# A change to a kernel

A Trainium2 kernel in Tile for eight cores. Each change is traced through the code before it is run; then its result is given, and at the end why.

## The inputs

From the reference program:

~~~python
D_MODEL = 1024
BATCH = 1
SEQ = 256
DEPTH = 2
N_A_LAYERS = DEPTH // 2
N_B_LAYERS = DEPTH - N_A_LAYERS
EPS = 1e-6
GLA_HEADS = 4
GLA_QK_TOT = D_MODEL // 2
GLA_V_TOT = D_MODEL
GLA_DK = GLA_QK_TOT // GLA_HEADS
GLA_DV = GLA_V_TOT // GLA_HEADS
GLA_GATE_RANK = 16
GLA_TAU = 16.0
GLA_CHUNK = 64
GLA_SPLITS = [GLA_QK_TOT, 2 * GLA_QK_TOT, 2 * GLA_QK_TOT + GLA_V_TOT, 2 * GLA_QK_TOT + 2 * GLA_V_TOT]
GLA_IN_TOT = 2 * GLA_QK_TOT + 2 * GLA_V_TOT + GLA_GATE_RANK
FOX_HD = 64
FOX_HEADS = D_MODEL // FOX_HD
FOX_BLOCK = 128
KV_SPLITS = [D_MODEL, 2 * D_MODEL]
KV_TOT = 2 * D_MODEL + FOX_HEADS
PEER_HEADS = 8
PEER_KEYS = 128
PEER_N = PEER_KEYS * PEER_KEYS
PEER_TOPK = 16
PEER_DHALF = 128
PEER_DQ = 2 * PEER_DHALF
PEER_CHUNK = 128
kernel_name = "yoco_gla_fox_peer_hybrid"
_drawn_inputs = setup_float32
def setup_float32(seed: int = 0) -> dict:
    key = jax.random.key(0)
    ks = jax.random.split(key, 20)
    f32 = jnp.float32
    D = D_MODEL
    nrm = lambda k, shp, sc: jax.random.normal(k, shp, f32) * sc
    return {
        'x': nrm(ks[0], (BATCH, SEQ, D), 1.0),
        'norm_mix': 1.0 + nrm(ks[1], (DEPTH, D), 0.02),
        'norm_ffn': 1.0 + nrm(ks[2], (DEPTH, D), 0.02),
        'gla_w_in': nrm(ks[3], (N_A_LAYERS, D, GLA_IN_TOT), D ** -0.5),
        'gla_w_g2': nrm(ks[4], (N_A_LAYERS, GLA_GATE_RANK, GLA_QK_TOT), GLA_GATE_RANK ** -0.5),
        'gla_b_g': nrm(ks[5], (N_A_LAYERS, GLA_QK_TOT), 0.5),
        'gla_norm_o': 1.0 + nrm(ks[6], (N_A_LAYERS, GLA_V_TOT), 0.02),
        'gla_w_o': nrm(ks[7], (N_A_LAYERS, GLA_V_TOT, D), 0.5 * GLA_V_TOT ** -0.5),
        'kv_norm': 1.0 + nrm(ks[8], (D,), 0.02),
        'kv_w': nrm(ks[9], (D, KV_TOT), D ** -0.5),
        'fox_b_f': jax.random.uniform(ks[10], (FOX_HEADS,), f32, 1.0, 4.0),
        'fox_w_q': nrm(ks[11], (N_B_LAYERS, D, D), D ** -0.5),
        'fox_w_o': nrm(ks[12], (N_B_LAYERS, D, D), 0.5 * D ** -0.5),
        'peer_w_q': nrm(ks[13], (DEPTH, D, PEER_HEADS * PEER_DQ), D ** -0.5),
        'peer_sub_keys': nrm(ks[14], (DEPTH, PEER_HEADS, 2, PEER_KEYS, PEER_DHALF), PEER_DHALF ** -0.5),
        'peer_u': nrm(ks[15], (DEPTH, PEER_N, D), D ** -0.5),
        'peer_v': nrm(ks[16], (DEPTH, PEER_N, D), PEER_HEADS ** -0.5),
        'norm_final': 1.0 + nrm(ks[17], (D,), 0.02),
    }
def setup_float32(seed=0):
    import zlib
    import numpy as np
    out = dict(_drawn_inputs(seed))
    spreads = {}
    factors = {'kv_norm': 4.488, 'norm_final': 2.874}
    for name, (base, spread) in spreads.items():
        noise = np.random.default_rng([zlib.crc32(name.encode()), seed]).standard_normal(out[name].shape)
        drawn = base * np.exp(spread * noise) if base else spread * noise
        out[name] = __import__('jax').numpy.asarray(drawn.astype(out[name].dtype))
    for name, factor in factors.items():
        out[name] = (out[name] * factor).astype(out[name].dtype)
    return out
def setup_inputs():
    return {k: jnp.asarray(v).astype(jnp.bfloat16) for k, v in setup_float32(0).items()}
~~~

## The kernel

This version passes the check below.

~~~python
from contextlib import ExitStack
from concourse import mybir
import concourse.bass as bass
BF = mybir.dt.bfloat16
F32 = mybir.dt.float32
HF = mybir.dt.float16
I32 = mybir.dt.int32
ALU = mybir.AluOpType
AF = mybir.ActivationFunctionType
AX = mybir.AxisListType
GROUP = [list(range(8))]
SP = ("core_a", "core_b", "hbm")
HEAD = ("core_a", "core_b")
EPS = 1e-6
LOGEXP = "natural_log_exp_and_others"
GELU = "gelu_and_others"
DEPTH = 3
def input_shard_spec():
    return {
        "peer_u": (None, SP, None),
        "peer_v": (None, SP, None),
        "peer_w_q": (None, None, SP),
        "peer_sub_keys": (None, SP, None, None, None),
        "gla_w_g2": (None, None, HEAD),
        "gla_b_g": (None, HEAD),
        "gla_norm_o": (None, SP),
        "gla_w_o": (None, None, SP),
        "fox_w_o": (None, None, SP),
        "fox_w_q": (None, None, SP),
        "fox_b_f": (SP,),
    }
class Kernel:
    def __init__(self, tc, ins, out, ctx):
        self.tc, self.nc, self.ins, self.out = tc, tc.nc, ins, out
        self.cst = ctx.enter_context(tc.sbuf_pool(name="cst", bufs=1))
        self.wts = ctx.enter_context(tc.sbuf_pool(name="wts", bufs=1))
        self.act = ctx.enter_context(tc.sbuf_pool(name="act", bufs=1))
        self.ps = ctx.enter_context(tc.psum_pool(name="ps", bufs=1))
        self.bulk = []
        self.res, self.ht, self.w, self.gr, self.bs, self.rb, self.rc, self.rx, self.og = {}, {}, {}, {}, {}, {}, {}, {}, {}
    def bank(self, name):
        return self.ps.tile([128, 512], F32, name=name, tag="bank", bufs=6)
    def tbank(self, name, dt=HF):
        return self.ps.tile([128, 1024], dt, name=name, tag="tbank", bufs=2)
    def sb(self, shape, dt, name, tag=None, bufs=None):
        return self.act.tile(shape, dt, name=name, tag=tag or name, bufs=bufs)
    def t5(self, name, shape=None, dt=F32):
        return self.sb(shape or [128, 128], dt, name, tag="t5", bufs=16)
    def exchange(self, out, in_, **kw):
        with self.tc.collective(replica_groups=GROUP, shared_outs=[out], sems=1) as cc:
            inc = cc.remote_dma_broadcast_einops(out, in_, remote_sem=cc.sems[0], **kw)
            cc.wait_inc(cc.sems[0], inc, acquire=[out])
    def gather(self, name, src, tag, bufs):
        full = self.sb([128, 8, 128], HF, name, tag=tag, bufs=bufs)
        self.exchange(full[:], src, repeat="R p f -> S p R f")
        return full
    def setup(self):
        nc, cst = self.nc, self.cst
        g = nc.gpsimd
        self.ident = cst.tile([128, 128], BF, name="ident")
        g.memset(self.ident[:], 1.0)
        g.affine_select(out=self.ident[:], in_=self.ident[:], pattern=[[-1, 128]], compare_op=ALU.is_equal, fill=0.0, base=0, channel_multiplier=1)
        self.ident16 = cst.tile([128, 128], HF, name="ident16")
        nc.vector.tensor_copy(self.ident16[:], self.ident[:])
        self.identf = cst.tile([128, 128], F32, name="identf")
        nc.vector.tensor_copy(self.identf[:], self.ident[:])
        self.ones16 = cst.tile([128, 128], HF, name="ones16")
        nc.vector.memset(self.ones16[:], 1.0)
        self.onesb = cst.tile([128, 1], BF, name="onesb")
        nc.vector.memset(self.onesb[:], 1.0 / 1024)
        self.onesf = cst.tile([128, 128], F32, name="onesf")
        nc.vector.memset(self.onesf[:], 1.0)
        self.mhalf = cst.tile([128, 1], F32, name="mhalf")
        nc.vector.memset(self.mhalf[:], -0.5)
        self.eps = cst.tile([128, 1], F32, name="eps")
        nc.vector.memset(self.eps[:], EPS)
        self.m01 = cst.tile([128, 128], BF, name="m01")
        g.memset(self.m01[:], 1.0)
        g.affine_select(out=self.m01[:], in_=self.m01[:], pattern=[[1, 128]], compare_op=ALU.is_ge, fill=0.0, base=0, channel_multiplier=-1)
        self.mneg = cst.tile([128, 128], BF, name="mneg")
        g.memset(self.mneg[:], 0.0)
        g.affine_select(out=self.mneg[:], in_=self.mneg[:], pattern=[[-1, 128]], compare_op=ALU.is_ge, fill=-1e30, base=0, channel_multiplier=1)
        self.iota_i = cst.tile([128, 256], I32, name="iota_i")
        g.iota(self.iota_i[:], pattern=[[0, 2], [1, 128]], base=0, channel_multiplier=0)
        self.iota_b = cst.tile([128, 128, 8], HF, name="iota_b")
        g.iota(self.iota_b[:], pattern=[[1, 128], [0, 8]], base=0, channel_multiplier=0, allow_small_or_imprecise_dtypes=True)
        self.sel = cst.tile([2, 2, 128], BF, name="sel")
        g.memset(self.sel[:], 1.0)
        g.affine_select(out=self.sel[:], in_=self.sel[:], pattern=[[-1, 2], [0, 128]], compare_op=ALU.is_equal, fill=0.0, base=0, channel_multiplier=1)
    def load(self, shape, src, name, pool=None, eng=None, tag=None, bufs=None):
        t = (pool or self.wts).tile(shape, BF, name=name, tag=tag or name, bufs=bufs)
        self.pace((eng or self.nc.sync).dma_start(out=t[:], in_=src))
        return t
    def pace(self, dma):
        if len(self.bulk) >= DEPTH and self.paced:
            self.tc.add_manual_dep(dma.ins, self.bulk[-DEPTH].ins.name, mybir.DependencyInfo(mybir.DependencyClass.Sync, mybir.DependencyReason.DATA), reason="pace")
        self.bulk.append(dma)
    def kp(self, ap):
        return ap.rearrange("(k p) e -> p k e", p=128)
    def load_first(self):
        nc, ins = self.nc, self.ins
        self.paced = False
        xr = ins["x"][0].rearrange("(t p) d -> p t d", p=128)
        self.x = [self.load([128, 1024], xr[:, t, :], f"x{t}", pool=self.act, tag="big2", bufs=8) for t in range(2)]
        nr = self.cst.tile([43, 128], BF, name="nrow")
        for lo, n, src in ((0, 16, ins["norm_mix"].rearrange("l (k p) -> (l k) p", p=128)), (16, 16, ins["norm_ffn"].rearrange("l (k p) -> (l k) p", p=128)),
                           (32, 8, ins["kv_norm"].rearrange("(k p) -> k p", p=128)), (40, 1, ins["gla_b_g"][:, :]), (41, 1, ins["gla_norm_o"][:, :])):
            nc.scalar.dma_start(out=nr[lo:lo + n, :], in_=src)
        self.nrow = nr
        pid = nc.sync.partition_id()
        self.pid = pid
        hd = pid // 2
        w = ins["gla_w_in"][0]
        self.wl = self.load([128, 8, 16], self.kp(w[:, 3072:3088]), "wl")
        self.wg2 = self.load([16, 128], ins["gla_w_g2"][0], "wg2", eng=nc.scalar)
        self.wk = self.load([128, 8, 128], self.kp(w[:, bass.ds(hd * 128 + 512, 128)]), "wk")
        self.wq = self.load([128, 8, 128], self.kp(w[:, bass.ds(hd * 128, 128)]), "wq")
        self.wv = self.wts.tile([128, 8, 2, 128], BF, name="wv")
        self.pace(nc.sync.dma_start(out=self.wv[:, :, 0, :], in_=self.kp(w[:, bass.ds(pid * 128 + 1024, 128)])))
        self.pace(nc.sync.dma_start(out=self.wv[:, :, 1, :], in_=self.kp(w[:, bass.ds(hd * 512 + 1152 - pid * 128, 128)])))
        self.wr = self.load([128, 8, 128], self.kp(w[:, bass.ds(pid * 128 + 2048, 128)]), "wr")
        self.paced = True
        self.u, self.v, self.wpq, self.sk, self.kt, self.wq16 = {}, {}, {}, {}, {}, {}
        self.u[0], self.v[0] = [], []
        self.load_u(0, range(2))
        self.xsl = self.load([128, 2, 128], xr[:, :, bass.ds(pid * 128, 128)], "xsl", pool=self.act)
        self.wo = {0: self.load([128, 8, 128], self.kp(ins["gla_w_o"][0]), "wo0")}
        self.load_u(0, range(2, 4))
        self.load_route(0)
        self.load_u(0, range(4, 8))
        self.load_v(0)
    def load_second(self):
        nc, ins, pid = self.nc, self.ins, self.pid
        kv = ins["kv_w"]
        self.u[1], self.v[1] = [], []
        self.ff = self.load([128, 8, 2], self.kp(kv[:, bass.ds(pid * 2 + 2048, 2)]), "ff")
        self.fk = self.load([128, 8, 128], self.kp(kv[:, bass.ds(pid * 128, 128)]), "fk", tag="wk")
        self.fq = self.load([128, 8, 128], self.kp(ins["fox_w_q"][0]), "fq", tag="wq")
        self.fv = self.load([128, 8, 128], self.kp(kv[:, bass.ds(pid * 128 + 1024, 128)]), "fv", tag="wr")
        bf = self.cst.tile([2, 1], BF, name="bf")
        nc.sync.dma_start(out=bf[:], in_=ins["fox_b_f"].rearrange("(e o) -> e o", o=1))
        self.bff = self.cst.tile([2, 1], F32, name="bff")
        nc.vector.tensor_copy(self.bff[:], bf[:])
        self.wo[1] = self.load([128, 8, 128], self.kp(ins["fox_w_o"][0]), "wo1", tag="wo0")
        self.gfin = self.cst.tile([128, 1024], BF, name="gfin")
        self.pace(nc.sync.dma_start(out=self.gfin[:], in_=ins["norm_final"][:].partition_broadcast(128)))
        self.load_u(1, range(4))
        self.load_route(1)
    def load_u(self, layer, which):
        u = self.ins["peer_u"][layer].rearrange("(i p) d -> p i d", p=128)
        self.u[layer] += [self.load([128, 2, 1024], u[:, 2 * i:2 * i + 2, :], f"u{layer}_{i}", tag="u", bufs=4) for i in which]
    def load_v(self, layer):
        v = self.ins["peer_v"][layer].rearrange("(i p) d -> p i d", p=128)
        self.v[layer] = [self.load([128, 2, 1024], v[:, 2 * i:2 * i + 2, :], f"v{layer}_{i}", tag="v", bufs=8) for i in range(8)]
    def load_route(self, layer):
        self.wpq[layer] = self.load([128, 8, 256], self.kp(self.ins["peer_w_q"][layer]), f"wpq{layer}", tag="wpq", bufs=1)
        self.sk[layer] = self.load([128, 2, 128], self.ins["peer_sub_keys"][layer, 0].rearrange("c n d -> n c d"), f"sk{layer}", tag="sk", bufs=2)
    def prep_norms(self):
        tb = self.tbank("tnv", BF)
        self.nc.tensor.transpose(tb[:, 0:42], self.nrow[0:42, :], self.ident[0:42, 0:42])
        self.nv = self.cst.tile([128, 42], BF, name="nv")
        self.nvf = self.cst.tile([128, 42], F32, name="nvf")
        self.nc.vector.tensor_copy(self.nvf[:], tb[:, 0:42])
        self.nc.vector.tensor_copy(self.nv[:], tb[:, 0:42])
    def fold(self, w, gi):
        n = w.shape[2]
        out = w[:].bitcast(HF)
        self.nc.gpsimd.tensor_tensor(out, w[:], self.nv[:, gi:gi + 8].unsqueeze(2).to_broadcast([128, 8, n]), ALU.mult)
        return out
    def prep_u(self, layer, gi):
        nc = self.nc
        ut = self.wts.tile([128, 8, 2048], HF, name=f"ut{layer}", tag="ut")
        self.ut = ut
        for q in range(2):
            for k in range(8):
                tb = self.tbank(f"tu{layer}_{q}_{k}", BF)
                for e in range(8):
                    i = 8 * q + e
                    nc.tensor.transpose(tb[:, 128 * e:128 * e + 128], self.u[layer][i // 2][:, i % 2, 128 * k:128 * k + 128], self.ident[:])
                dst, g = ut[:, k, 1024 * q:1024 * q + 1024], self.nvf[:, gi + k:gi + k + 1]
                if k in (1, 3, 6):
                    nc.scalar.activation(dst, tb[:], AF.Copy, scale=g)
                else:
                    nc.vector.tensor_scalar(dst, tb[:], g, None, ALU.mult)
                yield
    def u_groups(self, n):
        for _ in range(n):
            next(self.ugen, None)
    def fold_act(self, w, gi):
        out = w[:].bitcast(HF)
        for k in range(8):
            self.nc.scalar.activation(out[:, k, :], w[:, k, :], AF.Copy, scale=self.nvf[:, gi + k:gi + k + 1])
        return out
    def prep_keys(self, layer):
        nc = self.nc
        tb = self.tbank(f"tk{layer}", BF)
        for c in range(2):
            nc.tensor.transpose(tb[:, 128 * c:128 * c + 128], self.sk[layer][:, c, :], self.ident[:])
        kt = self.sb([128, 2, 128], BF, f"kt{layer}", tag="kt", bufs=2)
        nc.vector.tensor_copy(kt[:].rearrange("p c n -> p (c n)"), tb[:, 0:256])
        self.kt[layer] = kt
    def proj(self, ps, w, h):
        for k in range(8):
            self.nc.tensor.matmul(ps, lhsT=w(k), rhs=h[:, k, :], start=k == 0, stop=k == 7)
    def stats(self, ht, name, key):
        nc = self.nc
        sq = self.sb([128, 8, 128], BF, "sq" + name, tag="big2", bufs=8)
        nc.scalar.activation(sq[:], ht[:], AF.Square)
        pn = self.bank("pn" + name)
        for k in range(8):
            nc.tensor.matmul(pn[:, 128:129], lhsT=sq[:, k, :], rhs=self.onesb[:], start=k == 0, stop=k == 7)
        v = self.sb([128, 1], F32, "rv" + name, tag="rv", bufs=2)
        rc = self.sb([128, 1], F32, "rc" + name, tag="rc", bufs=4)
        nc.scalar.activation(v[:], pn[:, 128:129], AF.Identity, bias=self.eps[:])
        nc.gpsimd.tensor_tensor(rc[:], v[:], self.mhalf[:], ALU.pow)
        self.rc[key] = rc
        yield
        dg = self.sb([128, 128], HF, "dg" + name, tag="dg", bufs=2)
        nc.vector.tensor_scalar(dg[:], self.ident16[:], rc[:], None, ALU.mult)
        nc.tensor.matmul(pn[:, 0:128], lhsT=self.ones16[:], rhs=dg[:], start=True, stop=True)
        rb = self.sb([128, 128], HF, "rb" + name, tag="rb", bufs=3)
        nc.scalar.activation(rb[:], pn[:, 0:128], AF.Copy)
        self.rb[key] = rb
        yield
    def input_norm(self):
        nc = self.nc
        ss = self.sb([128, 2], F32, "ss_x")
        junk = [self.sb([128, 1024], BF, f"junk{t}", tag="big2", bufs=8) for t in range(2)]
        nc.scalar.activation(junk[0][:], self.x[0][:], AF.Square, scale=1.0 / 32, accum_out=ss[:, 0:1])
        nc.vector.scalar_tensor_tensor(junk[1][:], self.x[1][:], 1.0 / 1024, self.x[1][:], ALU.mult, ALU.mult, accum_out=ss[:, 1:2])
        rs = self.sb([128, 2], F32, "rs_x")
        nc.scalar.activation(rs[:], ss[:], AF.Ln, bias=self.eps[:])
        nc.scalar.activation(rs[:], rs[:], AF.Exp, scale=-0.5)
        xs, tb, hns = [], [], []
        for t in range(2):
            xs.append(self.sb([128, 1024], HF, f"xs{t}", tag="big2", bufs=8))
            nc.vector.tensor_scalar(xs[t][:], self.x[t][:], rs[:, t:t + 1], None, ALU.mult)
            tb.append(self.tbank(f"tx{t}"))
            for k in range(8):
                nc.tensor.transpose(tb[t][:, 128 * k:128 * k + 128], xs[t][:, 128 * k:128 * k + 128], self.ident16[:])
        g = self.nv[:, 0:8].unsqueeze(2).to_broadcast([128, 8, 128])
        for t in range(2):
            hn = self.sb([128, 8, 128], HF, f"hn0_{t}", tag="big2", bufs=8)
            tv = tb[t][:].rearrange("p (k t) -> p k t", k=8)
            nc.vector.tensor_tensor(hn[:, 0:5, :], tv[:, 0:5, :], g[:, 0:5, :], ALU.mult)
            for k in range(5, 8):
                nc.scalar.activation(hn[:, k, :], tv[:, k, :], AF.Copy, scale=self.nvf[:, k:k + 1])
            hns.append(hn)
        return hns
    def input_res(self):
        nc = self.nc
        tb = self.tbank("txs", BF)
        for t in range(2):
            nc.tensor.transpose(tb[:, 128 * t:128 * t + 128], self.xsl[:, t, :], self.ident[:])
            self.res[t] = self.sb([128, 128], F32, f"res0_{t}", tag="res", bufs=4)
            nc.vector.tensor_copy(self.res[t][:], tb[:, 128 * t:128 * t + 128])
    def gla(self, hns):
        nc = self.nc
        V, S, PE = nc.vector, nc.scalar, nc.tensor
        R2 = range(2)
        bg, go = self.nvf[:, 40:41], self.nvf[:, 41:42]
        sc = 128.0 ** -0.5
        pz = [self.bank(f"pz{h}") for h in R2]
        pk = [self.bank(f"pk{h}") for h in R2]
        gl = [self.sb([16, 128], HF, f"gl{h}") for h in R2]
        az, mz, c, dm, em, ep, eo, kd, qd, xo, rm, sr = [[self.t5(f"{x}{h}") for h in R2] for x in ("az", "mz", "cum", "dm", "em", "ep", "eo", "kd", "qd", "xo", "rm", "sr")]
        vb = [self.sb([128, 256], HF, f"vb{h}") for h in R2]
        at = [self.sb([128, 2, 128], HF, f"at{h}") for h in R2]
        for h in R2:
            self.proj(pz[h][0:16, 256:384], lambda k: self.wl[:, k, :], hns[h])
            V.tensor_copy(gl[h][:], pz[h][0:16, 256:384])
        for h in R2:
            PE.matmul(pz[h][:, 0:128], lhsT=self.wg2[:], rhs=gl[h][:], start=True, stop=True)
            V.tensor_scalar(mz[h][:], pz[h][:, 0:128], bg, 0.0, ALU.add, ALU.min)
            S.activation(az[h][:], pz[h][:, 0:128], AF.Abs, bias=bg)
            S.activation(az[h][:], az[h][:], AF.Exp, scale=-1.0)
            S.activation(az[h][:], az[h][:], AF.Ln, bias=1.0)
        for h in R2:
            self.proj(pk[h][:, 0:128], lambda k: self.wk[:, k, :], hns[h])
        for h in R2:
            self.proj(pk[h][:, 128:256], lambda k: self.wq[:, k, :], hns[h])
        for h in R2:
            V.tensor_tensor_scan(c[h][:], mz[h][:], az[h][:], 0.0, ALU.add, ALU.subtract)
            V.tensor_scalar(dm[h][:], c[h][:], c[h][:, 63:64], 640.0, ALU.subtract, ALU.min)
            V.tensor_scalar(dm[h][:], dm[h][:], -640.0, None, ALU.max)
            S.activation(em[h][:], dm[h][:], AF.Exp, scale=-1.0 / 16)
            S.activation(ep[h][:], dm[h][:], AF.Exp, scale=1.0 / 16)
            if h == 0:
                cb = self.sb([128, 1], F32, "cb")
                V.tensor_scalar(cb[:], c[0][:, 127:128], 1.0 / 16, None, ALU.mult)
                S.activation(eo[0][:], c[0][:], AF.Exp, scale=-1.0 / 16, bias=cb[:])
            else:
                S.activation(eo[1][:], c[1][:], AF.Exp, scale=1.0 / 16)
        for h in R2:
            for k in range(8):
                PE.matmul(pk[h][:, 256:512], lhsT=hns[h][:, k, :], rhs=self.wv[:, k, :, :].rearrange("p a b -> p (a b)"), start=k == 0, stop=k == 7)
        for h in R2:
            self.proj(pz[h][:, 128:256], lambda k: self.wr[:, k, :], hns[h])
        for h in R2:
            V.tensor_tensor(kd[h][:], pk[h][:, 0:128], em[h][:], ALU.mult)
            V.scalar_tensor_tensor(qd[h][:], pk[h][:, 128:256], sc, ep[h][:], ALU.mult, ALU.mult)
            if h == 0:
                V.tensor_tensor(xo[0][:], pk[0][:, 0:128], eo[0][:], ALU.mult)
            else:
                V.scalar_tensor_tensor(xo[1][:], pk[1][:, 128:256], sc, eo[1][:], ALU.mult, ALU.mult)
            S.activation(vb[h][:], pk[h][:, 256:512], AF.Copy)
        self.u_groups(2)
        pt = self.bank("pt")
        PE.matmul(pt[:, 0:128], lhsT=kd[0][:], rhs=qd[0][:], start=True, stop=True)
        PE.matmul(pt[:, 128:256], lhsT=kd[1][:], rhs=qd[1][:], start=True, stop=True)
        PE.matmul(pt[:, 256:384], lhsT=xo[0][:], rhs=xo[1][:], start=True, stop=True)
        V.tensor_tensor(at[0][:, 0, :], pt[:, 0:128], self.m01[:], ALU.mult)
        V.tensor_tensor(at[1][:, 0, :], pt[:, 128:256], self.m01[:], ALU.mult)
        S.activation(at[1][:, 1, :], pt[:, 256:384], AF.Copy)
        for h in R2:
            V.tensor_scalar(rm[h][:], pz[h][:, 128:256], -40.0, None, ALU.max)
        po = [self.bank(f"po{h}") for h in R2]
        sq = [self.sb([128, 256], F32, f"sqo{h}") for h in R2]
        ro = [self.t5(f"ro{h}") for h in R2]
        for h in R2:
            for e in R2:
                o = po[h][:, 128 * e:128 * e + 128]
                PE.matmul(o, lhsT=vb[h][:, 128 * e:128 * e + 128], rhs=at[h][:, 0, :], start=True, stop=h == 0)
                if h:
                    PE.matmul(o, lhsT=vb[0][:, 128 * e:128 * e + 128], rhs=at[1][:, 1, :], start=False, stop=True)
            S.activation(sq[h][:], po[h][:, 0:256], AF.Square, scale=1.0 / 16)
            for e in R2:
                PE.matmul(po[h][:, 256:384], lhsT=self.onesf[:], rhs=sq[h][:, 128 * e:128 * e + 128], start=e == 0, stop=e == 1)
            S.activation(rm[h][:], rm[h][:], AF.Exp, scale=-1.0)
            S.activation(rm[h][:], rm[h][:], AF.Ln, bias=1.0)
            S.activation(rm[h][:], rm[h][:], AF.Exp, scale=-1.0)
            V.scalar_tensor_tensor(sr[h][:], pz[h][:, 128:256], go, rm[h][:], ALU.mult, ALU.mult)
            S.activation(ro[h][:], po[h][:, 256:384], AF.Ln, bias=self.eps[:])
            S.activation(ro[h][:], ro[h][:], AF.Exp, scale=-0.5)
            V.tensor_tensor(sr[h][:], po[h][:, 0:128], sr[h][:], ALU.mult)
            ob = self.sb([128, 128], HF, f"ob{h}", tag="ob", bufs=4)
            V.tensor_tensor(ob[:], sr[h][:], ro[h][:], ALU.mult)
            self.og[h] = self.gather(f"og{h}", ob[:], "ag", 4)
    def out_proj(self, og, layer, hf):
        pw = self.bank(f"pw{layer}{hf}")
        self.proj(pw[:, 0:128], lambda k: self.wo[layer][:, k, :], og)
        self.ht[hf] = self.add_residual(pw[:, 0:128], f"m{layer}{hf}", hf)
    def add_residual(self, ps, name, hf, gather=True):
        nc = self.nc
        res = self.sb([128, 128], F32, "res" + name, tag="res", bufs=4)
        hb = self.sb([128, 128], HF, "hb" + name, tag="hb", bufs=3)
        nc.vector.tensor_tensor(hb[:], ps, self.res[hf][:], ALU.add)
        nc.vector.tensor_tensor(res[:], ps, self.res[hf][:], ALU.add)
        self.res[hf] = res
        if not gather:
            return hb
        return self.gather("ht" + name, hb[:], "ag", 4)
    def route(self, layer, hf, ht):
        nc = self.nc
        V, S = nc.vector, nc.scalar
        n = f"{layer}{hf}"
        T = lambda shape, dt, name: self.sb(shape, dt, name + n, tag="r" + name, bufs=2)
        pq = self.bank("pq" + n)
        qt = T([128, 2, 128], HF, "qt")
        for c in range(2):
            self.proj(pq[:, 128 * c:128 * c + 128], lambda k: self.wq16[layer][:, k, 128 * c:128 * c + 128], ht)
        S.activation(qt[:].rearrange("p a b -> p (a b)"), pq[:, 0:256], AF.Copy)
        for c in range(2):
            nc.tensor.matmul(pq[:, 256 + 128 * c:384 + 128 * c], lhsT=qt[:, c, :], rhs=self.kt[layer][:, c, :], start=True, stop=True)
        yield
        sp = T([128, 2, 128], I32, "sp")
        V.scalar_tensor_tensor(sp[:].rearrange("p a b -> p (a b)"), pq[:, 256:512].bitcast(I32), -128, self.iota_i[:], ALU.bitwise_and, ALU.bitwise_or)
        spf = sp[:].bitcast(F32)
        st = T([128, 2, 16], F32, "st")
        sx = T([128, 2, 128], F32, "sx")
        for c in range(2):
            V.max(st[:, c, 0:8], spf[:, c, :])
        for c in range(2):
            V.match_replace(sx[:, c, :], st[:, c, 0:8], spf[:, c, :], -3e38)
        for c in range(2):
            V.max(st[:, c, 8:16], sx[:, c, :])
        yield
        sti = st[:].bitcast(I32)
        ids = T([128, 2, 16], I32, "ids")
        m = T([128, 2], F32, "m")
        V.tensor_tensor(m[:, 0:1], st[:, 0, 0:1], st[:, 1, 0:1], ALU.add)
        V.tensor_scalar(ids[:, 0, :], sti[:, 0, :], 127, 7, ALU.bitwise_and, ALU.logical_shift_left)
        V.scalar_tensor_tensor(m[:, 1:2], m[:, 0:1], -1.0, m[:, 0:1], ALU.mult, ALU.max)
        V.tensor_scalar(ids[:, 1, :], sti[:, 1, :], 127, None, ALU.bitwise_and)
        V.tensor_scalar(m[:, 1:2], m[:, 1:2], 1e-18, 0.0625, ALU.max, ALU.mult)
        cs = T([128, 60], F32, "cs")
        ci = T([128, 60], I32, "ci")
        s1 = T([128, 16], F32, "s1")
        def pairs(o, a, b):
            yield o[:, 0:16], a[:, 0:1].to_broadcast([128, 16]), b
            yield o[:, 16:31], a[:, 1:16], b[:, 0:1].to_broadcast([128, 15])
            for lo, na, nb, at in ((1, 3, 7, 31), (4, 4, 2, 52)):
                yield o[:, at:at + na * nb].rearrange("p (a b) -> p a b", a=na), a[:, lo:lo + na].unsqueeze(2).to_broadcast([128, na, nb]), b[:, 1:1 + nb].unsqueeze(1).to_broadcast([128, na, nb])
        for o, a, b in pairs(ci, ids[:, 0, :], ids[:, 1, :]):
            V.tensor_tensor(o, a, b, ALU.bitwise_or)
        V.tensor_scalar(s1[:], st[:, 0, :], m[:, 0:1], m[:, 1:2], ALU.subtract, ALU.subtract)
        for o, a, b in pairs(cs, s1[:], st[:, 1, :]):
            V.tensor_tensor(o, a, b, ALU.add)
        cp = T([128, 60], I32, "cp")
        V.scalar_tensor_tensor(cp[:], cs[:].bitcast(I32), -16384, ci[:], ALU.bitwise_and, ALU.bitwise_or)
        cpf = cp[:].bitcast(F32)
        yield
        bs = T([128, 16], F32, "bs")
        cx = T([128, 60], F32, "cx")
        V.max(bs[:, 0:8], cpf)
        V.match_replace(cx[:], bs[:, 0:8], cpf, -3e38)
        V.max(bs[:, 8:16], cx[:])
        self.bs[hf] = bs
        yield
    def gates(self, layer, hf):
        nc = self.nc
        V, S = nc.vector, nc.scalar
        n = f"{layer}{hf}"
        T = lambda shape, dt, name: self.sb(shape, dt, name + n, tag="r" + name, bufs=2)
        bs, rc = self.bs[hf], self.rc[hf]
        dd = T([128, 16], F32, "dd")
        th = T([128, 16], F32, "th")
        V.tensor_scalar(dd[:], bs[:], bs[:, 0:1], rc[:], ALU.subtract, ALU.mult)
        S.activation(th[:], dd[:], AF.Tanh, scale=0.5)
        bsi = bs[:].bitcast(I32)
        rt = T([128, 3, 16], HF, "rt")
        ij = T([128, 2, 16], I32, "ij")
        V.tensor_scalar(ij[:, 0, :], bsi, 7, 127, ALU.logical_shift_right, ALU.bitwise_and)
        V.tensor_scalar(ij[:, 1, :], bsi, 127, None, ALU.bitwise_and)
        V.tensor_copy(rt[:, 0:2, :], ij[:])
        ge = T([128, 16], F32, "ge")
        z = T([128, 1], F32, "z")
        V.tensor_scalar(dd[:], th[:], -1.0, 1.0, ALU.mult, ALU.add)
        V.reciprocal(dd[:], dd[:])
        V.scalar_tensor_tensor(ge[:], th[:], 1.0, dd[:], ALU.add, ALU.mult, accum_out=z[:])
        V.reciprocal(z[:], z[:])
        V.tensor_scalar(rt[:, 2, :], ge[:], z[:], None, ALU.mult)
        yield
        tr = self.tbank("trt" + n)
        nc.tensor.transpose(tr[0:48, 0:128], rt[:].rearrange("p q k -> p (q k)"), self.ident16[:])
        rs = T([48, 128], HF, "rs")
        V.tensor_copy(rs[:], tr[0:48, 0:128])
        rx = T([128, 3, 16], HF, "rx")
        self.exchange(rx[:], rs[:], rearrange="R (q k) (S t) -> S (R k) q t", sizes={"q": 3, "k": 16, "S": 8, "R": 8})
        self.rx[hf] = rx
        yield
    def gate_matrix(self, layer, hf):
        nc = self.nc
        V, S = nc.vector, nc.scalar
        n = f"{layer}{hf}"
        rx = self.rx[hf]
        gs = self.sb([128, 8, 16, 16], HF, "gs" + n, tag="gs", bufs=2)
        for q in range(2):
            sl = slice(8 * q, 8 * q + 8)
            bc = lambda r: rx[:, r, sl].unsqueeze(1).to_broadcast([128, 128, 8])
            jo = self.sb([128, 128, 8], HF, f"jo{n}{q}", tag="jo", bufs=2)
            io = self.sb([128, 128, 8], HF, f"io{n}{q}", tag="io", bufs=2)
            V.tensor_tensor(io[:], self.iota_b[:], bc(0), ALU.is_equal)
            V.tensor_tensor(jo[:], self.iota_b[:], bc(1), ALU.is_equal)
            V.tensor_tensor(io[:], io[:], bc(2), ALU.mult)
            yield
            for b in range(2):
                pg = self.bank(f"pg{n}_{q}{b}")
                for tt in range(4):
                    t = 4 * b + tt
                    nc.tensor.matmul(pg[:, 128 * tt:128 * tt + 128], lhsT=jo[:, :, t], rhs=io[:, :, t], start=True, stop=True)
                t0 = 8 * q + 4 * b
                S.activation(gs[:, :, :, t0:t0 + 4].rearrange("p s i t -> p t s i"), pg[:].rearrange("p (t s i) -> p t s i", t=4, s=8), AF.Copy)
            yield
        gr = self.sb([128, 8, 16, 16], HF, "gr" + n, tag="gr", bufs=2)
        self.exchange(gr[:], gs[:], rearrange="R p S i t -> S p R i t")
        self.gr[hf] = gr
        yield
    def normed(self, layer, hf):
        if hf == 0:
            self.hnp = self.sb([128, 8, 256], HF, f"hnp{layer}", tag="hnp")
        self.nc.gpsimd.tensor_tensor(self.hnp[:, :, 128 * hf:128 * hf + 128], self.ht[hf][:], self.rb[hf][:].unsqueeze(1).to_broadcast([128, 8, 128]), ALU.mult)
    def hidden(self, layer):
        self.w = self.sb([128, 16, 256], HF, f"w{layer}", tag="w")
        for b in range(8):
            ph = self.bank(f"ph{layer}_{b}")
            for e in range(2):
                i = 2 * b + e
                self.proj(ph[:, 256 * e:256 * e + 256], lambda k: self.ut[:, k, 128 * i:128 * i + 128], self.hnp)
            self.nc.scalar.activation(self.w[:, 2 * b:2 * b + 2, :].rearrange("p a b -> p (a b)"), ph[:], AF.Gelu)
            yield
    def experts_out(self, layer, hf):
        nc = self.nc
        gr = self.gr[hf]
        ts = slice(128 * hf, 128 * hf + 128)
        po = [self.bank(f"pvo{layer}{hf}_{b}") for b in range(2)]
        for q in range(4):
            wv = self.w[:, 4 * q:4 * q + 4, ts].rearrange("p i (r t) -> p r i t", r=8)
            nc.vector.tensor_tensor(wv, wv, gr[:, :, 4 * q:4 * q + 4, :], ALU.mult)
        for i in range(16):
            for b in range(2):
                nc.tensor.matmul(po[b][:], lhsT=self.w[:, i, ts], rhs=self.v[layer][i // 2][:, i % 2, 512 * b:512 * b + 512], start=i == 0, stop=i == 15)
            if i % 4 == 3 and i < 15:
                yield
        vo = self.sb([128, 8, 128], HF, f"vo{layer}{hf}", tag="big2", bufs=8)
        nc.vector.tensor_copy(vo[:, 0:4, :].rearrange("p a b -> p (a b)"), po[0][:])
        nc.scalar.activation(vo[:, 4:8, :].rearrange("p a b -> p (a b)"), po[1][:], AF.Copy)
        vr = self.sb([128, 8, 128], HF, f"vr{layer}{hf}", tag="vr", bufs=2)
        self.exchange(vr[:], vo[:], rearrange="R p S f -> S p R f")
        yield
        pr = self.bank(f"prs{layer}{hf}")
        for r in range(8):
            if layer == 0:
                nc.tensor.matmul(pr[:, 0:128], lhsT=vr[:, r, :], rhs=self.ident16[:], start=r == 0, stop=r == 7)
            else:
                nc.tensor.matmul(pr[:, 0:128], lhsT=self.ident16[:], rhs=vr[:, r, :], start=r == 0, stop=False)
        if layer == 0:
            self.ht[hf] = self.add_residual(pr[:, 0:128], f"p{layer}{hf}", hf)
        else:
            nc.tensor.matmul(pr[:, 0:128], lhsT=self.res[hf][:], rhs=self.identf[:], start=False, stop=True)
            ft = self.sb([128, 128], HF, f"ft{hf}", tag="ob", bufs=4)
            nc.vector.tensor_copy(ft[:], pr[:, 0:128])
            self.ht[hf] = self.gather(f"fa{hf}", ft[:], "ag", 4)
        yield
    def fox(self, hf, ht):
        nc = self.nc
        V, S = nc.vector, nc.scalar
        n = str(hf)
        st = self.stats(ht, "f" + n, hf)
        next(st)
        pf = self.bank("pf" + n)
        self.proj(pf[0:2, 384:512], lambda k: self.ff[:, k, :], ht)
        self.proj(pf[:, 0:128], lambda k: self.fk[:, k, :], ht)
        self.proj(pf[:, 128:256], lambda k: self.fq[:, k, :], ht)
        for k in range(8):
            nc.tensor.matmul(pf[:, 256:384], lhsT=ht[:, k, :], rhs=self.fv[:, k, :], start=k == 0, stop=k == 7)
        yield
        next(st)
        rb, rc = self.rb[hf], self.rc[hf]
        z, az, mz, c = [self.t5(x + n, [2, 128]) for x in ("fz", "faz", "fmz", "fc")]
        V.tensor_tensor(z[:], pf[0:2, 384:512], rb[0:2, :], ALU.mult)
        S.activation(az[:], z[:], AF.Abs, bias=self.bff[:])
        V.tensor_scalar(mz[:], z[:], self.bff[:], 0.0, ALU.add, ALU.min)
        S.activation(az[:], az[:], AF.Exp, scale=-1.0)
        S.activation(az[:], az[:], AF.Ln, bias=1.0)
        if hf == 0:
            self.fch = self.sb([2, 256], BF, "fch")
            self.fcl = self.sb([2, 256], BF, "fcl")
            self.fkb = self.sb([128, 256], HF, "fkb")
            self.fvb = self.sb([128, 2, 128], HF, "fvb")
            self.fcl_last = self.sb([2, 1], F32, "fclast")
        kb, vb, ch, cl = self.fkb, self.fvb, self.fch, self.fcl
        sl = slice(128 * hf, 128 * hf + 128)
        V.tensor_tensor_scan(c[:], mz[:], az[:], self.fcl_last[:] if hf else 0.0, ALU.add, ALU.subtract)
        if hf == 0:
            V.tensor_copy(self.fcl_last[:], c[:, 127:128])
        V.tensor_scalar(ch[:, sl], c[:], -1.0, None, ALU.mult)
        V.scalar_tensor_tensor(cl[:, sl], c[:], -1.0, ch[:, sl], ALU.mult, ALU.subtract)
        qb = self.sb([128, 128], HF, "fqb" + n, tag="fqb", bufs=2)
        V.tensor_tensor(kb[:, sl], pf[:, 0:128], rb[:], ALU.mult)
        V.scalar_tensor_tensor(qb[:], pf[:, 128:256], 0.125, rb[:], ALU.mult, ALU.mult)
        S.activation(vb[:, hf, :], pf[:, 256:384], AF.Copy, scale=rc[:])
        yield
        nk = 128 * (hf + 1)
        mx = self.sb([128, 2], F32, "fmx" + n, tag="fmx", bufs=2)
        s = [self.bank(f"fs{n}{h}")[:, 0:nk] for h in range(2)]
        for h in range(2):
            d = s[h]
            r = slice(64 * h, 64 * h + 64)
            nc.tensor.matmul(d, lhsT=qb[r, :], rhs=kb[r, 0:nk], start=True, stop=False)
            nc.tensor.matmul(d, lhsT=self.sel[:, h, :], rhs=ch[:, 0:nk], start=False, stop=False)
            nc.tensor.matmul(d, lhsT=self.sel[:, h, :], rhs=cl[:, 0:nk], start=False, stop=False)
            nc.tensor.matmul(d[:, nk - 128:nk], lhsT=self.ident[:], rhs=self.mneg[:], start=False, stop=True)
        for h in range(2):
            V.tensor_reduce(mx[:, h:h + 1], s[h], axis=AX.X, op=ALU.max)
        V.tensor_scalar(mx[:], mx[:], -1.0, None, ALU.mult)
        p = self.sb([128, 2, nk], HF, "fp" + n)
        sm = self.sb([128, 2], F32, "fsm" + n, tag="fsm", bufs=2)
        for h in range(2):
            S.activation(p[:, h, :], s[h], AF.Exp, bias=mx[:, h:h + 1], accum_out=sm[:, h:h + 1])
        V.reciprocal(sm[:], sm[:])
        yield
        tb = self.tbank("ftb" + n)
        pT = self.sb([128, 2, nk], HF, "fpT" + n)
        for h in range(2):
            V.tensor_scalar(p[:, h, :], p[:, h, :], sm[:, h:h + 1], None, ALU.mult)
            for b in range(hf + 1):
                nc.tensor.transpose(tb[:, nk * h + 128 * b:nk * h + 128 * b + 128], p[:, h, 128 * b:128 * b + 128], self.ident16[:])
        V.tensor_copy(pT[:].rearrange("p a b -> p (a b)"), tb[:, 0:2 * nk])
        yield
        po = self.bank("fpo" + n)
        for h in range(2):
            for b in range(hf + 1):
                nc.tensor.matmul(po[64 * h:64 * h + 64, 0:128], lhsT=vb[:, b, 64 * h:64 * h + 64], rhs=pT[:, h, 128 * b:128 * b + 128], start=b == 0, stop=b == hf)
        ob = self.sb([128, 128], HF, "fob" + n, tag="ob", bufs=4)
        V.tensor_copy(ob[:], po[:, 0:128])
        self.og[hf] = self.gather("fog" + n, ob[:], "ag", 4)
        yield
    def final(self, hf):
        nc = self.nc
        n = str(hf)
        fa = self.ht[hf]
        ss = self.sb([128, 2], F32, "ss_f" + n)
        junk = self.sb([128, 8, 128], BF, "junkf" + n, tag="big2", bufs=8)
        nc.scalar.activation(junk[:], fa[:], AF.Square, scale=1.0 / 32, accum_out=ss[:, 0:1])
        nc.vector.tensor_scalar(ss[:, 0:1], ss[:, 0:1], EPS, None, ALU.add)
        nc.gpsimd.tensor_tensor(ss[:, 1:2], ss[:, 0:1], self.mhalf[:], ALU.pow)
        o = self.sb([128, 1024], BF, "ofin" + n, tag="big2", bufs=8)
        for h in range(2):
            sl = slice(512 * h, 512 * h + 512)
            nc.vector.scalar_tensor_tensor(o[:, sl], fa[:].rearrange("p r d -> p (r d)")[:, sl], ss[:, 1:2], self.gfin[:, sl], ALU.mult, ALU.mult)
            nc.sync.dma_start(out=self.out[0, 128 * hf:128 * hf + 128, sl], in_=o[:, sl])
    def step(self, gen, n=1):
        for _ in range(n):
            next(gen)
    def peer_front(self, layer, tail=lambda: None):
        A, B = 0, 1
        step = self.step
        stats = [self.stats(self.ht[h], f"p{layer}{h}", h) for h in (A, B)]
        route = [self.route(layer, h, self.ht[h]) for h in (A, B)]
        gates = [self.gates(layer, h) for h in (A, B)]
        gm = [self.gate_matrix(layer, h) for h in (A, B)]
        hid = self.hidden(layer)
        step(stats[A])
        step(route[A], 2)
        step(stats[A])
        self.normed(layer, A)
        step(route[A])
        self.u_groups(16)
        step(stats[B])
        step(route[B])
        step(route[A])
        step(gates[A])
        step(route[B])
        step(stats[B])
        self.normed(layer, B)
        step(gates[A])
        step(hid)
        step(route[B])
        step(hid)
        step(route[B])
        step(gates[B])
        step(hid, 2)
        step(gates[B])
        step(hid)
        step(gm[A])
        step(hid)
        step(gm[A])
        step(hid)
        step(gm[A])
        step(hid)
        step(gm[A], 2)
        step(gm[B], 4)
        tail()
        step(gm[B])
    def run(self):
        nc = self.nc
        nc.scalar.preload_act_table_set(LOGEXP)
        self.load_first()
        self.setup()
        E = mybir.EngineType
        with self.tc.manual_schedule(engines={E.PE, E.Activation, E.DVE, E.Pool}):
            self.body()
    def body(self):
        nc = self.nc
        A, B = 0, 1
        step = self.step
        self.prep_norms()
        hns = self.input_norm()
        self.wq16[0] = self.fold(self.wpq[0], 16)
        self.ugen = self.prep_u(0, 16)
        self.gla(hns)
        self.input_res()
        self.prep_keys(0)
        nc.scalar.preload_act_table_set(GELU)
        self.u_groups(2)
        self.out_proj(self.og[A], 0, A)
        self.u_groups(2)
        self.out_proj(self.og[B], 0, B)
        self.u_groups(4)
        self.load_second()
        def tail():
            nc.scalar.preload_act_table_set(LOGEXP)
            self.ff = self.fold(self.ff, 32)
        self.peer_front(0, tail)
        self.ugen = self.prep_u(1, 24)
        vs = [self.experts_out(0, h) for h in (A, B)]
        self.fk = self.fold_act(self.fk, 32)
        step(vs[A], 4)
        self.fq = self.fold_act(self.fq, 8)
        step(vs[B], 2)
        step(vs[A])
        self.fv = self.fold_act(self.fv, 32)
        step(vs[B], 2)
        fox = [self.fox(A, self.ht[A])]
        step(fox[A])
        step(vs[B])
        step(fox[A])
        self.u_groups(2)
        step(fox[A], 2)
        fox.append(self.fox(B, self.ht[B]))
        step(fox[B])
        step(fox[A])
        step(fox[B])
        self.u_groups(2)
        step(fox[B])
        self.out_proj(self.og[A], 1, A)
        self.wq16[1] = self.fold_act(self.wpq[1], 24)
        self.prep_keys(1)
        step(fox[B], 2)
        nc.scalar.preload_act_table_set(GELU)
        self.load_u(1, range(4, 8))
        self.load_v(1)
        self.u_groups(4)
        self.out_proj(self.og[B], 1, B)
        self.peer_front(1)
        vs = [self.experts_out(1, h) for h in (A, B)]
        step(vs[A], 4)
        step(vs[B], 2)
        step(vs[A])
        step(vs[B], 2)
        self.final(A)
        step(vs[B])
        self.final(B)
def kernel(tc, ins, outs):
    with ExitStack() as ctx:
        Kernel(tc, ins, outs[0], ctx).run()
~~~

## The check

Each version is built for the chip and then run in the instruction-level simulator with its race detector on. The run must end, and the outputs must be finite and agree with the reference within bounds. A version can fail by a data race, a semaphore race, a deadlock, NaN or inf, wrong values, a read of memory that it has not written, or a refusal by the build. The simulator fills memory that was never written with NaN and refuses most reads of bytes that still belong to an earlier tile. Tile gives a tile its slot at its first write; tiles of one tag take their slots in the order in which the code first writes them, while other ready work may be reordered; a deadlock over slots is found when the kernel is built.

## Change 1, to the kernel above

~~~diff
--- before.py
+++ after.py
@@ -148,7 +148,7 @@
         self.load_route(1)
     def load_u(self, layer, which):
         u = self.ins["peer_u"][layer].rearrange("(i p) d -> p i d", p=128)
-        self.u[layer] += [self.load([128, 2, 1024], u[:, 2 * i:2 * i + 2, :], f"u{layer}_{i}", tag="u", bufs=4) for i in which]
+        self.u[layer] += [self.load([128, 2, 1024], u[:, 2 * i:2 * i + 2, :], f"u{layer}_{i}", tag="u", bufs=8) for i in which]
     def load_v(self, layer):
         v = self.ins["peer_v"][layer].rearrange("(i p) d -> p i d", p=128)
         self.v[layer] = [self.load([128, 2, 1024], v[:, 2 * i:2 * i + 2, :], f"v{layer}_{i}", tag="v", bufs=8) for i in range(8)]
@@ -448,8 +448,8 @@
         for q in range(2):
             sl = slice(8 * q, 8 * q + 8)
             bc = lambda r: rx[:, r, sl].unsqueeze(1).to_broadcast([128, 128, 8])
-            jo = self.sb([128, 128, 8], HF, f"jo{n}{q}", tag="jo", bufs=2)
-            io = self.sb([128, 128, 8], HF, f"io{n}{q}", tag="io", bufs=2)
+            jo = self.sb([128, 128, 8], HF, f"jo{n}{q}", tag="jo", bufs=3)
+            io = self.sb([128, 128, 8], HF, f"io{n}{q}", tag="io", bufs=3)
             V.tensor_tensor(io[:], self.iota_b[:], bc(0), ALU.is_equal)
             V.tensor_tensor(jo[:], self.iota_b[:], bc(1), ALU.is_equal)
             V.tensor_tensor(io[:], io[:], bc(2), ALU.mult)
~~~

### Trace

1. The hunks.
   - Hunk 1: `load_u` changes tag "u" in pool `wts` from `bufs=4` to `bufs=8`. The shape [128, 2, 1024] BF is unchanged.
   - Hunk 2: `gate_matrix` changes tags "jo" and "io" in pool `act` from `bufs=2` to `bufs=3`. The shape [128, 128, 8] HF is unchanged.
   - No PSUM tag, semaphore, index or instruction operand changes.

2. Hunk 1, slot order. The layer 0 tiles u0_0 to u0_7 take slots 0 to 7, where u0_4 formerly waited for u0_0. `load_second` then runs `self.load_u(1, range(4))`, so u1_0 reuses the slot of u0_0, whose last readers are the transposes in `prep_u(0, 16)`. Later `self.load_u(1, range(4, 8))` reuses the slots of u0_4 to u0_7. Could a load wait on something behind it? The transposes of layer 0 are all written before `load_second` or inside `peer_front(0, tail)` at `self.u_groups(16)`, and none needs a layer 1 load. The wait has fewer conditions than with four slots, so no slot cycle arises here.

3. Hunk 1, pacing. `pace` makes each bulk DMA wait for `self.bulk[-DEPTH]`, three loads earlier. The list order is unchanged, so each edge still points backward. More slots only remove slot waits.

4. Hunk 2, slot order. Each half has q = 0, 1, so layer 0 writes four jo and four io tiles: 00/0, 00/1, 01/0, 01/1. With three slots the fourth reuses slot 0 after the matmuls `lhsT=jo[:, :, t], rhs=io[:, :, t]` of half A, q = 0, which are written earlier. Every tile is fully written by its `is_equal` before being read. Ordering closes.

5. Space: the growth is 4 × 4096 = 16384 bytes for "u" and 2 × 2048 = 4096 for "jo" and "io", in all 20480 bytes per partition. Is there room? The three SBUF pools are all entered in `__init__` through `ctx` and live to the end, so their tags add. Small tiles are rounded to 32 bytes.

6. `cst`. The six 2-byte tiles of 128 columns (ident, ident16, ones16, m01, mneg, nrow) give 1536; identf and onesf 1024; iota_i 1024; iota_b 2048; sel 512; gfin 2048; nv and nvf 96 + 192; onesb, mhalf, eps, bf, bff 160. Sum: 8640.

7. `wts` after the change.
   - wl and wg2 512; wk, wq, wr, wo0 8192; wv 4096; wpq 4096; sk 1024; ff 32: together 17952.
   - ut is 8 × 2048 × 2 = 32768; v is 8 × 4096 = 32768; u is now 8 × 4096 = 32768.
   - Sum: 116256, formerly 99872. The layer 1 weights share tags wk, wq, wr and wo0.

8. `act` after the change.
   - big2 16384; xsl 512; t5 8192; ag 8192; rv and rc 192; dg and rb 1280; ss_x and rs_x 64; res 2048: 36864.
   - gl 512; vb and at 2048; cb 32; sqo 2048; ob 1024; hb 768; kt 1024: 7456, running 44320.
   - The route and gate tags are 4800 per set, two sets 9600: 53920.
   - gs 8192; gr 8192; hnp 4096; w 8192; vr 4096: 32768, running 86688.
   - jo and io now 6144 each: 12288, running 98976.
   - fox: fch, fcl, fkb, fvb 2048; fclast 32; fqb 512; fmx and fsm 128; fp and fpT 3072: 5792, running 104768. ss_f 64 brings 104832.

9. Total after: 8640 + 116256 + 104832 = 229728 bytes. Total before: 229728 − 20480 = 209248. The Trainium skill's SBUF page gives 224 KiB active per partition, less 16 KiB of descriptor scratch, about 208 KiB = 212992 bytes usable. The earlier total fits with 3744 bytes spare, which agrees with the passing kernel. The new total is over by 16736 bytes.

10. Could rounding or tag sharing rescue it? The rounding adds well under 2 KiB in all, against an excess of over 16 KiB. Hunk 1 alone, at 16384, also exceeds the 3744 spare, while hunk 2 alone, at 4096, exceeds it by 352. No pool is closed early and no other tag shrinks.

11. Weighing: the ordering of both hunks is sound, but the slots cannot be placed. Allocation happens at the build, before any instruction runs, so this is met first on every schedule. The forecast is a refusal for lack of SBUF space.

Verdict before the run: the build refuses it (chance of passing: 3 in 100).

### Result

The version was refused by the build.

~~~text
ValueError: Not enough space for pool "act" with 102.375 kb per partition, max_allocated=0 in MemoryType.SB. There was 85.875 kb per partition left
Pool allocated at kernel.py:37
~~~

## Trying a fix

Steps 9 and 10 found it: pool "act" needs 102.375 kb and 85.875 kb is left, 16896 bytes short. Tag "u" adds 16384, jo and io 4096. A repair must free both excesses: one twelve-slot tag for u and v, and 1024 bytes from fp sharing the at tags.

~~~diff
--- before.py
+++ after.py
@@ -149,8 +149,8 @@
     def load_u(self, layer, which):
         u = self.ins["peer_u"][layer].rearrange("(i p) d -> p i d", p=128)
-        self.u[layer] += [self.load([128, 2, 1024], u[:, 2 * i:2 * i + 2, :], f"u{layer}_{i}", tag="u", bufs=8) for i in which]
+        self.u[layer] += [self.load([128, 2, 1024], u[:, 2 * i:2 * i + 2, :], f"u{layer}_{i}", tag="v", bufs=12) for i in which]
     def load_v(self, layer):
         v = self.ins["peer_v"][layer].rearrange("(i p) d -> p i d", p=128)
-        self.v[layer] = [self.load([128, 2, 1024], v[:, 2 * i:2 * i + 2, :], f"v{layer}_{i}", tag="v", bufs=8) for i in range(8)]
+        self.v[layer] = [self.load([128, 2, 1024], v[:, 2 * i:2 * i + 2, :], f"v{layer}_{i}", tag="v", bufs=12) for i in range(8)]
     def load_route(self, layer):
         self.wpq[layer] = self.load([128, 8, 256], self.kp(self.ins["peer_w_q"][layer]), f"wpq{layer}", tag="wpq", bufs=1)
@@ -565,5 +565,5 @@
             V.tensor_reduce(mx[:, h:h + 1], s[h], axis=AX.X, op=ALU.max)
         V.tensor_scalar(mx[:], mx[:], -1.0, None, ALU.mult)
-        p = self.sb([128, 2, nk], HF, "fp" + n)
+        p = self.sb([128, 2, nk], HF, "fp" + n, tag="at" + n)
         sm = self.sb([128, 2], F32, "fsm" + n, tag="fsm", bufs=2)
         for h in range(2):
~~~

The act pool falls to 101.375 kb with 101.875 kb left, 512 bytes spare. All eight u0 tiles still load without a slot wait. Then v0_4 to v0_7 reuse slots of u0_0 to u0_3, u1_4 onward those of layer 0 v tiles, and the last v1 tiles those of u1_0 to u1_3. Each release is written before any use of the waiting tile. A slot deadlock is the main new risk, judged small. Chance of passing: 88 in 100.

The patched version passed the check.

The run confirms that the slots fit and no deadlock arises; it was not run on a chip. The patch cures the shortage and keeps all three changes of depth in part or whole: jo and io have three slots, but u and v share twelve, as many as they had together before the change, so the 16384 bytes added for u are taken back. v0_4 to v0_7 now wait for u0_0 to u0_3. "free both excesses": there is one excess, of 16896 bytes, and the patch frees 17408. fpT could share the vb tags likewise; that was not run.

## Why change 1 failed

The rule that decides the case is that the slots of all tags in pools open together must fit one partition; the message shows it, and the Trainium skill's SBUF page gives about 208 KiB usable. Each tag costs its slot count times its largest tile. Before the change, four u slots and two each of jo and io kept the total inside the partition with 3584 bytes spare, so either hunk alone would overflow.

On a chip. The build refuses this version, so no program exists and nothing reaches a chip.

The trace in hindsight. The forecast was right. Steps 5 to 9 decided it; step 8's total for "act" holds exactly.

False numbers, each 160 bytes off:
- Step 9, "3744 bytes spare", used again in step 10: 20480 of growth less the excess of 16896 leaves 3584.
- Step 9, "over by 16736 bytes": the excess is 16896.
- Step 10, "exceeds it by 352": 4096 − 3584 = 512.

The printed tiles of `cst` and `wts` recount to 8640 and 116256, so the 160 bytes lie outside them or in the page's "about 208 KiB"; the source is not shown. Step 3 is also too wide where it says that `pace` makes each bulk DMA wait: the loads issued while `self.paced` is False, early in `load_first`, get no edge. The ordering of eight separate u slots in steps 2 and 3 was not tested by any run, since the patched version shares twelve slots between u and v. The three-slot jo and io order of step 4 passed in the patched version.

To carry over. When a change raises `bufs` on SBUF tags, multiply each added slot by its bytes per partition and compare the sum with the spare over all pools open together; here each of the two hunks would overflow alone.
